# A change to a kernel

A Trainium2 kernel in raw Bass for eight cores. Each change is traced through the code before it is run; then its result is given, and at the end why.

## The inputs

From the reference program:

~~~python
D_MODEL = 2048
BATCH = 4
SEQ = 4096
DEPTH = 1
HEAD_DIM = 128
D_ATTN = D_MODEL // 2
N_ATTN_HEADS = D_ATTN // HEAD_DIM
D_GMLP = D_MODEL - D_ATTN
N_GMLP_HEADS = D_GMLP // HEAD_DIM
D_MIX = D_ATTN + D_GMLP
CHUNK = 128
Q_BLOCK = 128
D_FF = 4 * D_MODEL
EPS = 1e-6
def setup_inputs(seed: int = 0) -> dict:
    key = jax.random.key(seed)
    ks = jax.random.split(key, 20)
    L = DEPTH
    nrm = jax.random.normal
    x = nrm(ks[0], (BATCH, SEQ, D_MODEL), jnp.float32)
    norm_mix_g = 1.0 + 0.02 * nrm(ks[1], (L, D_MODEL), jnp.float32)
    w_qkv = nrm(ks[2], (L, D_MODEL, 3 * D_ATTN), jnp.float32) * D_MODEL ** -0.5
    w_f = nrm(ks[3], (L, D_MODEL, N_ATTN_HEADS), jnp.float32) * 0.1 * D_MODEL ** -0.5
    w_g = nrm(ks[4], (L, D_MODEL, 2 * D_GMLP), jnp.float32) * D_MODEL ** -0.5
    w_in = jnp.concatenate([w_qkv, w_f, w_g], axis=-1)
    b_f = jax.random.uniform(ks[5], (L, N_ATTN_HEADS), jnp.float32, 1.0, 5.0)
    gmlp_ln_g = 1.0 + 0.02 * nrm(ks[6], (L, D_GMLP), jnp.float32)
    gmlp_ln_b = 0.02 * nrm(ks[7], (L, D_GMLP), jnp.float32)
    w_s = nrm(ks[8], (L, N_GMLP_HEADS, CHUNK, CHUNK), jnp.float32) * CHUNK ** -0.5
    b_s = 1.0 + 0.1 * nrm(ks[9], (L, N_GMLP_HEADS, CHUNK), jnp.float32)
    attn_out_g = 1.0 + 0.02 * nrm(ks[10], (L, D_ATTN), jnp.float32)
    gmlp_out_g = 1.0 + 0.02 * nrm(ks[11], (L, D_GMLP), jnp.float32)
    w_out = nrm(ks[12], (L, D_MIX, D_MODEL), jnp.float32) * D_MIX ** -0.5
    norm_ffn_g = 1.0 + 0.02 * nrm(ks[13], (L, D_MODEL), jnp.float32)
    w_ff1 = nrm(ks[14], (L, D_MODEL, D_FF), jnp.float32) * D_MODEL ** -0.5
    w_ff2 = nrm(ks[15], (L, D_FF, D_MODEL), jnp.float32) * D_FF ** -0.5
    norm_final_g = 1.0 + 0.02 * nrm(ks[16], (D_MODEL,), jnp.float32)
    return {"x": x, "norm_mix_g": norm_mix_g, "w_in": w_in, "b_f": b_f,
            "gmlp_ln_g": gmlp_ln_g, "gmlp_ln_b": gmlp_ln_b, "w_s": w_s, "b_s": b_s,
            "attn_out_g": attn_out_g, "gmlp_out_g": gmlp_out_g, "w_out": w_out,
            "norm_ffn_g": norm_ffn_g, "w_ff1": w_ff1, "w_ff2": w_ff2,
            "norm_final_g": norm_final_g}
~~~

## The kernel

This version passes the check below. Parts that the changes do not touch are left out, as marked.

~~~python
import contextlib
import itertools
import numpy as np
import concourse.bass as bass
import concourse.mybir as mybir
from concourse.bass_utils import run_bass_kernel_spmd
F32 = mybir.dt.float32
BF16 = mybir.dt.bfloat16
U8 = mybir.dt.uint8
I32 = mybir.dt.int32
AF = mybir.ActivationFunctionType
ALU = mybir.AluOpType
BIG = 30000.0
EPS = 1e-6
GELU = AF.Gelu_apprx_tanh
DM = 2048
NH = 8
DFF = 8192
NCH = 4
KC = DM // 128
DA = NH * 128
EC = 2 * NH
NOWN = NCH * 512
NTOT = 2 * NOWN
DIN = 5 * DA + NH
NT = 2 * NCH
NBLK = NTOT // 128
NDG = DM // 512
NFG = DFF // 2048
NPG = NH // 4
NQC = NOWN // 512
SCALE = 1.0 / float(np.sqrt(128.0))
ORDER = list(range(NCH, NT)) + list(range(NCH))
class Arena:
    def __init__(self, nc, nbytes):
        self.nc = nc
        slab = nc.alloc_sbuf_tensor("arena", [128, nbytes], U8)
        self.base = nc.lookup_mloc(slab).addr
        self.size = nbytes
        self.off = 0
        self.n = 0
    def alloc(self, name, shape, dtype):
        nb = (4 if dtype == F32 else 2) * int(np.prod(shape[1:]))
        off = (self.off + 31) // 32 * 32
        assert off + nb <= self.size, "SBUF arena overflow at %s: %d + %d > %d" % (name, off, nb, self.size)
        self.n += 1
        t = self.nc.alloc_sbuf_tensor_at("%s_%d" % (name, self.n), list(shape), dtype, offset=self.base + off)
        self.off = off + nb
        return t
class Chain:
    def __init__(self, e, sem):
        self.e, self.sem, self.n = e, sem, 0
    def did(self, ins):
        ins.then_inc(self.sem, 1)
        self.n += 1
    def settle(self):
        self.e.wait_ge(self.sem, self.n)
def build():
    nc = bass.Bass("TRN2", target_bir_lowering=False)
    def din(name, shape):
        return nc.dram_tensor(name, list(shape), F32, kind="ExternalInput").ap()
# ... lines 62 to 67 left out
    w_ff2 = din("w_ff2", [DFF, DM])
    g1col_d = din("g1col", [128, KC])
    g2col_d = din("g2col", [128, KC])
    gfin_d = din("gfin", [1, DM])
    gacol_d = din("gacol", [128, NH])
# ... lines 73 to 78 left out
    out_d = nc.dram_tensor("out", [NOWN, DM], F32, kind="ExternalOutput").ap()
    def dscr(name, shape):
        return nc.dram_tensor(name, list(shape), BF16, kind="Internal").ap()
# ... lines 82 to 84 left out
    F_d = nc.dram_tensor("F_d", [NH, NOWN], F32, kind="Internal").ap()
# ... lines 86 to 93 left out
    def mk_piece(name, src):
        pieces[name] = (dscr("wb_" + name, [128, 16, 512]), src.rearrange("(c p) n -> p c n", p=128))
    out_names = ["out%d" % d for d in range(NDG)]
    for dg in range(NDG):
        mk_piece(out_names[dg], w_out[:, dg * 512:(dg + 1) * 512])
    for fg in range(NFG):
        for fq in range(4):
            c0 = fg * 2048 + fq * 512
# ... lines 102 to 104 left out
    cast_order = out_names + ["ff1_0_%d" % i for i in range(4)]
    for fg in range(NFG):
        if fg + 1 < NFG:
            cast_order += ["ff1_%d_%d" % (fg + 1, i) for i in range(4)]
        cast_order += ["ff2_%d_%d" % (fg, i) for i in range(4)]
# ... lines 110 to 113 left out
    def then_piece(name, by, upto, slot=None):
        if slot is None:
            slot = n_ring[0] % 3
            n_ring[0] += 1
        n_slot[slot] += 1
        ring_order.append((name, slot, n_slot[slot], by, upto))
    def pieces_in_turn(names, by):
        for name in names:
            done[by] += 4
            then_piece(name, by, done[by])
    def pieces_at_once(names, by, at, slot):
        for i, name in enumerate(names):
            then_piece(name, by, done[by] + 13 + i, slot if i == at else None)
        done[by] += 16
    pieces_at_once(out_names, "op", 3, 3)
    for tt in range(NCH):
        pieces_in_turn(["ff1_0_%d" % fq for fq in range(4)], "f1")
        for fg in range(NFG):
            if fg + 1 < NFG:
                pieces_in_turn(["ff1_%d_%d" % (fg + 1, fq) for fq in range(4)], "f1")
            if fg == NFG - 1 and tt + 1 < NCH:
                pieces_in_turn(out_names, "op")
            if fg == NFG - 1 and tt == NCH - 1:
                pieces_at_once(["ff2_%d_%d" % (fg, dg) for dg in range(NDG)], "f2", 2, 4)
            else:
                pieces_in_turn(["ff2_%d_%d" % (fg, dg) for dg in range(NDG)], "f2")
    def out_stage(tt, b):
        return (ost_last if tt == NCH - 1 else ost)[b % 2]
    def by_block(at_once):
        return [(dg, b) for b in range(4) for dg in range(NDG)] if at_once else [(dg, b) for dg in range(NDG) for b in range(4)]
    op_order = [by_block(tt == 0) for tt in range(NCH)]
    f2_order = [[by_block(tt == NCH - 1 and fg == NFG - 1) for fg in range(NFG)] for tt in range(NCH)]
    A = Arena(nc, 207 * 1024)
    ident_f = A.alloc("ident_f", [128, 128], F32)
# ... lines 148 to 152 left out
    par = A.alloc("par", [128, 4], F32)
    g1col = A.alloc("g1col", [128, KC], F32)
    g2col = A.alloc("g2col", [128, KC], F32)
    gacol = A.alloc("gacol", [128, NH], F32)
    ggcol = A.alloc("ggcol", [128, NH], F32)
    bfb = A.alloc("bfb", [128, NH], F32)
    LF = A.alloc("LF", [128, NBLK, NH], F32)
    NEGF = A.alloc("NEGF", [128, NBLK, NH], F32)
    NEGFM = A.alloc("NEGFM", [128, NBLK // 2, NH], F32)
    SSQ = A.alloc("SSQ", [128, 2, NOWN // 128], F32)
    RR = A.alloc("RR", [128, 2, NOWN // 128], F32)
# ... lines 164 to 167 left out
    W = [A.alloc("W%d" % i, [128, KC, 512], BF16) for i in range(4)]
    kst = [A.alloc("kst%d" % i, [128, 4, 512], BF16) for i in range(2)]
    Wf = A.alloc("Wf", [128, KC, NH], BF16)
    hT = [A.alloc("hT%d" % i, [128, KC, 512], BF16) for i in range(4)]
    vst_off = A.off
    vst = A.alloc("vst", [128, NH, 4, 128], BF16)
# ... lines 174 to 201 left out
    TOT = A.alloc("TOT", [128, 2 * NCH, 4, NH], F32)
    Wc = A.alloc("Wc", [128, 2 * NCH, 4, NH], F32)
    CT = A.alloc("CT", [128, 2 * NCH, NH], F32)
    PT = A.alloc("PT", [128, NCH, NH], F32)
    RUN = A.alloc("RUN", [128, NCH, NH], F32)
    BASE = A.alloc("BASE", [128, 2 * NCH, NH], F32)
    OFF = A.alloc("OFF", [128, 2 * NCH, 4, NH], F32)
    FTM = A.alloc("FTM", [128, NBLK // 2, NH], F32)
    FH = A.alloc("FH", [128, 3, NH, NBLK // 2], BF16)
    NTB, NP = 3, 6
# ... lines 212 to 218 left out
    SQ = A.alloc("SQ", [128, 512], F32)
# ... lines 220 to 233 left out
    h_off = A.off
    h2T = A.alloc("h2T", [128, KC, 512], BF16)
    A.off = h_off
    mT = A.alloc("mT", [128, EC, 512], BF16)
# ... lines 238 to 244 left out
    A.off = at_off
    xnb2 = [A.alloc("xnb2_%d" % i, [128, DM], BF16) for i in range(4)]
    A.off = at_off
    ost_last = [A.alloc("ost_last%d" % i, [128, DM], F32) for i in range(2)]
# ... lines 249 to 259 left out
    ps = [nc.alloc_psum_tensor("ps%d" % i, [128, 512], F32) for i in range(8)]
    def psb(i):
        return ps[i][:].bitcast(BF16)
    PS_T, PS_R, PS_F, PS_SQ = (0, 1), (2, 3, 4, 5), 6, 0
# ... lines 264 to 267 left out
    def then_use(kind, t, pi, b):
        by = "D" if kind in "kq" else "A"
        n_by[by] += 1
        use_no[kind, t, pi, b] = len(use_by)
        use_by.append(by)
        use_cnt.append(n_by[by])
# ... lines 274 to 291 left out
    def use_done(kind, t, pi, b):
        return use_no[kind, t, pi, b] + 1
# ... lines 294 to 297 left out
    PS_S, PS_O, PS_L = (2, 3), (4, 5), (6, 7)
    PS_S0 = (0, 1, 2, 3)
    LOOK = 3
# ... lines 301 to 303 left out
    for qi in range(NCH):
        first = len(items)
        for h in range(NH):
            kbs = []
            for j in range(qi):
                kbs += [(0, j * 4 + b, False, None) for b in range(4)]
                kbs += [(1, j * 4 + b, False, None) for b in range(4)]
            kbs += [(1, qi * 4 + b, True, None) for b in range(4)]
            kbs += [(0, qi * 4 + b, False, b) for b in range(4)]
            for n, (ext, s, masked, dg) in enumerate(kbs):
# ... lines 314 to 316 left out
    NI, NU = len(items), NH * NCH
    N0 = tile_items[0][1]
    masks_to = []
    for it in items:
        masks_to.append((masks_to[-1] if masks_to else 0) + (it[6] is not None))
    def geom(it):
        c0 = 0 if it[6] is None else it[6] * 128
        return c0, 512 - c0
    def item_at(qi, k):
        first, n = tile_items[qi]
        return first + k if 0 <= k < n else None
    def unit_ending(qi, k):
        g = item_at(qi, k)
        return items[g][0] if g is not None and unit_last[items[g][0]] == g else None
    def sums_lag(qi):
        return LOOK + (1 if qi == 0 else 2)
    def n_steps(qi):
        return tile_items[qi][1] + sums_lag(qi) + 2
# ... lines 335 to 350 left out
    M_ALL = 2 * (NFG - 1) * 16 + 16
    def m_range(tt):
        return (4 if tt == 0 else 9), M_ALL - 11
    def steps_at(tt, m, j):
        if tt + 1 >= NCH:
            return range(0)
        m0, m1 = m_range(tt)
        if m < m0 or m >= m1:
            return range(0)
        p, n = 3 * (m - m0) + j, 3 * (m1 - m0)
        return range(n_steps(tt + 1) * p // n, n_steps(tt + 1) * (p + 1) // n)
    units_through = {}
    for tt in range(NCH - 1):
        for m in range(M_ALL):
            units_through[tt, m] = [u for j in range(3) for k in steps_at(tt, m, j)
                                    for u in [unit_ending(tt + 1, k - LOOK)] if u is not None]
    with contextlib.ExitStack() as es:
        def sem(name):
            return es.enter_context(nc.semaphore(name))
        s_cast = {name: sem("cast_" + name) for name in cast_order}
        s_const, s_gconst = sem("consts"), sem("gmlp_consts")
        s_w = {name: sem("w_" + name) for name in list(w_slot) + ["f"]}
        s_ring = [sem("ring%d" % i) for i in range(5)]
        s_x = [sem("xin%d" % i) for i in range(2)]
        s_kst = [sem("kst%d" % i) for i in range(2)]
        s_Fd = sem("F_stored")
        s_vst, s_mst = sem("vst"), sem("mst")
        s_uk, s_uv, s_uq, s_uf = [[sem("unit_%s%d" % (k, i)) for i in range(2)] for k in ("k", "v", "q", "f")]
        s_ast = [sem("ast_out%d" % i) for i in range(2)]
        s_gfin, s_mT = sem("gfin"), sem("mT")
        s_x1 = [sem("x1_%d" % i) for i in range(2)]
        s_out = [sem("out%d" % i) for i in range(2)]
        s_pool0, s_cst = sem("pool_consts"), sem("dve_consts")
        s_mm, s_f, s_tr = sem("group_done"), sem("f_done"), sem("transposed")
        s_mix, s_ssq = sem("mixed"), sem("ssq_done")
        s_evD, s_evA, s_fe, s_hT = sem("emptied_dve"), sem("emptied_act"), sem("f_emptied"), sem("hT_ready")
        s_sq, s_xn, s_dv = sem("x_squared"), sem("x_normed"), sem("dve_chain")
        s_vln, s_t1, s_gm, s_sqb, s_mw, s_ssqe = sem("vln"), sem("t1"), sem("gm"), sem("gm_squared"), sem("mst_written"), sem("ssq_emptied")
        s_lfe, s_lfl, s_cum, s_FH = sem("gate_exp"), sem("gate_log"), sem("gate_cum"), sem("FH_ready")
        s_ft, s_fsb = sem("F_transposed"), sem("F_copied")
        s_S, s_T, s_P, s_M, s_PV = sem("S"), sem("T"), sem("P"), sem("P_masked"), sem("PV")
        s_acc, s_sums, s_lnl = sem("P_added"), sem("sums"), sem("ln_sums")
        s_lc, s_an, s_pl, s_SQ, s_astw, s_ssqa = sem("Lc"), sem("an"), sem("pool_chain"), sem("SQ"), sem("ast"), sem("ssqa")
        s_RR = sem("RR")
        s_op, s_ope = sem("outproj"), sem("outproj_added")
        s_f1, s_relu, s_aT = sem("ff1"), sem("relu"), sem("aT")
        s_f2, s_f2e = sem("ff2"), sem("ff2_added")
        s_h2s, s_h2n, s_tr2, s_h2T = sem("x1_squared"), sem("x1_normed"), sem("x1_transposed"), sem("h2T")
        s_fs, s_fo = sem("final_squared"), sem("final_out")
        block = es.enter_context(nc.Block())
        s_done = {"op": s_op, "f1": s_f1, "f2": s_f2}
        N_SSQ = NCH * 4
        def projections_over(e):
            e.wait_ge(s_mm, len(use_by))
            e.wait_ge(s_ssq, N_SSQ)
            e.wait_ge(s_sqb, 2 * N_SSQ)
            e.wait_ge(s_evA, n_by["A"])
            e.wait_ge(s_evD, n_by["D"])
            e.wait_ge(s_mw, 2 * N_SSQ)
            e.wait_ge(s_ssqe, 1)
            for i in range(2):
                e.wait_ge(s_kst[i], 16 * (NT + NCH))
            e.wait_ge(s_vst, 16 * NT)
            e.wait_ge(s_mst, 16 * NCH)
        @block.sync
        def _(e):
            for dst, src in ((par[:, 0:1], par_d[:]), (g1col[:], g1col_d[:]), (g2col[:], g2col_d[:]), (gacol[:], gacol_d[:]),
                             (ggcol[:], ggcol_d[:]), (bfb[:], bf_d[0:1, :].partition_broadcast(128)), (wsTf[:], wsT_d[:])):
                e.dma_start(out=dst, in_=src).then_inc(s_const, 16)
            for n in range(4 * NT):
                tt, b = ORDER[n // 4], n % 4
                src, r0 = (x_own, tt * 512) if tt < NCH else (x_ext, (tt - NCH) * 512)
                if n >= 2:
                    e.wait_ge(s_xn, n - 1)
                e.dma_start(out=xin[n % 2][:], in_=src[r0 + b * 128:r0 + (b + 1) * 128, :]).then_inc(s_x[n % 2], 16)
            e.wait_ge(s_xn, 4 * NT)
            e.wait_ge(s_tr, 8 * NT)
            for dst, src in ((lng_b[:], lng_d[0:1, :].partition_broadcast(128)), (lnb_b[:], lnb_d[0:1, :].partition_broadcast(128)),
                             (bsb[:].rearrange("p h t -> p (h t)"), bs_d[0:1, :].partition_broadcast(128))):
                e.dma_start(out=dst, in_=src).then_inc(s_gconst, 16)
            ring, last = [0], {}
            def fill_ring(upto):
                while ring[0] < min(upto, len(ring_order)):
                    name, slot, n, by, until = ring_order[ring[0]]
                    e.wait_ge(s_cast[name], 16)
                    if slot in last:
                        e.wait_ge(s_done[last[slot][0]], last[slot][1])
                    elif slot == 4:
                        e.wait_ge(s_fo, 4 * (NCH - 1))
                    e.dma_start(out=wring[slot][:], in_=pieces[name][0][:]).then_inc(s_ring[slot], 16)
                    last[slot] = (by, until)
                    ring[0] += 1
            e.wait_ge(s_fsb, 1)
            e.dma_start(out=F_d.rearrange("h (b t) -> (h b) t", t=128), in_=Fsb[:]).then_inc(s_Fd, 16)
            def load_unit(u):
                qi, h, i = u // NH, u % NH, u % 2
                over = 0 if qi == 2 else 1
                if u >= 2:
                    e.wait_ge(s_PV, unit_last[u - 2] + 1)
                if qi >= 2 and h < 2:
                    e.wait_ge(s_fo, 4 * (qi - 1))
                n = (qi + 1) * 512
                e.dma_start(out=KTu[over][i][:, :, 0:n], in_=KTs[h, :, :].rearrange("p (x t) -> p x t", x=2)[:, :, 0:n]).then_inc(s_uk[i], 16)
                e.dma_start(out=Qu[i][:], in_=QTs[h, :, qi * 512:(qi + 1) * 512]).then_inc(s_uq[i], 16)
                e.dma_start(out=Fqb[i][:], in_=F_d[h:h + 1, qi * 512:(qi + 1) * 512].partition_broadcast(128)).then_inc(s_uf[i], 16)
                e.dma_start(out=Vu[over][i][:, :, 0:4 * (qi + 1), :], in_=Vs[h].rearrange("p (x s) d -> p x s d", x=2)[:, :, 0:4 * (qi + 1), :]).then_inc(s_uv[i], 16)
            def load_merged(tt):
                if tt >= 1:
                    e.wait_ge(s_f1, 64 * tt)
                for i in range(2):
                    e.wait_ge(s_ast[i], 16 * (NH // 2) * (tt + 1))
                e.dma_start(out=mT[:], in_=MTs[:, :, tt * 512:(tt + 1) * 512].rearrange("c p t -> p c t")).then_inc(s_mT, 16)
            def load_x1(tt):
                if tt >= 1:
                    e.wait_ge(s_PV, unit_last[NH * (tt + 1) - 1] + 1)
                e.dma_start(out=x1b[tt % 2][:], in_=x_own[tt * 512:(tt + 1) * 512, :].rearrange("(b p) d -> p b d", p=128)).then_inc(s_x1[tt % 2], 16)
            def load_gfin(tt):
                n = tile_items[tt + 1][0] + tile_items[tt + 1][1]
                e.wait_ge(s_PV, n)
                e.wait_ge(s_P, n)
                e.wait_ge(s_acc, n - N0)
                e.dma_start(out=gfin_b[:], in_=gfin_d[0:1, :].partition_broadcast(128)).then_inc(s_gfin, 16)
            e.wait_ge(s_mm, use_done("u", NCH - 1, NPG - 1, 3))
            for i in range(2):
                e.wait_ge(s_kst[i], 16 * (NT + NCH))
            e.wait_ge(s_vst, 16 * NT)
            e.wait_ge(s_Fd, 16)
            load_unit(0)
            load_unit(1)
            projections_over(e)
            load_unit(2)
            load_unit(3)
            load_x1(0)
            for u in range(4, NH):
                load_unit(u)
                fill_ring(u - 3)
            load_unit(NH)
            load_unit(NH + 1)
            load_merged(0)
            pos = 4
            for tt in range(NCH):
                nxt = tt + 1 < NCH
                m0, m1 = m_range(tt)
                fill_ring(pos + 2)
                for m in range(M_ALL):
                    if nxt and tt >= 1 and m == m0 - 4:
                        load_unit(NH * (tt + 1))
                        load_unit(NH * (tt + 1) + 1)
                    if m % 4 == 3:
                        fill_ring(pos + m // 4 + 3)
                    for u in units_through[tt, m] if nxt else ():
                        if (u + 2) // NH == tt + 1:
                            load_unit(u + 2)
                    if nxt and m == m1 + 1:
                        load_x1(tt + 1)
                        load_gfin(tt)
                    if nxt and m == m1 + 4:
                        load_merged(tt + 1)
                pos += M_ALL // 4
                if nxt:
                    fill_ring(pos + 4)
                    pos += 4
                pos += 4
            fill_ring(len(ring_order))
            for i in range(2):
                e.wait_ge(s_out[i], 16 * (2 * NCH))
        @block.tensor
        def _(e):
            ring = [0]
            def piece():
                name, slot, n, by, until = ring_order[ring[0]]
                ring[0] += 1
                e.wait_ge(s_ring[slot], 16 * n)
                return wring[slot]
            def bank_free(n):
                if n >= 4:
                    e.wait_ge(s_evD if use_by[n - 4] == "D" else s_evA, use_cnt[n - 4])
            def x_transpose(oi, b, half):
                n = 8 * oi + 2 * b + half
                e.wait_ge(s_xn, 4 * oi + b + 1)
                if n >= 2:
                    e.wait_ge(s_hT, n - 1)
                for c in range(8):
                    k = half * 8 + c
                    ins = e.transpose(out=psb(PS_T[half])[:, c * 128:(c + 1) * 128], in_=xnb[b][:, k * 128:(k + 1) * 128], identity=ident_b[:])
                ins.then_inc(s_tr, 1)
            def by_feature(kind, t, pi, j, hTt):
                n = use_no[kind, t, pi, j]
                name = "%s%d" % (kind, pi)
                e.wait_ge(s_w[name], 16)
                bank_free(n)
                for c in range(KC):
                    ins = e.matmul(ps[PS_R[n % 4]][:], lhsT=W[w_slot[name]][:, c, j * 128:(j + 1) * 128], rhs=hTt[:, c, :], start=(c == 0), stop=(c == KC - 1))
                ins.then_inc(s_mm, 1)
            def by_token(kind, t, pi, b, hTt):
                n = use_no[kind, t, pi, b]
                name = "%s%d" % (kind, pi)
                e.wait_ge(s_w[name], 16)
                bank_free(n)
                for c in range(KC):
                    ins = e.matmul(ps[PS_R[n % 4]][:], lhsT=hTt[:, c, b * 128:(b + 1) * 128], rhs=W[w_slot[name]][:, c, :], start=(c == 0), stop=(c == KC - 1))
                ins.then_inc(s_mm, 1)
            def mix(g):
                e.wait_ge(s_vln, g + 1)
                for hh in range(2):
                    bank = 7 if hh == 0 else PS_F
                    if g >= 1:
                        e.wait_ge(s_t1, 2 * (g - 1) + hh + 1)
                    for j in range(4):
                        h = hh * 4 + j
                        ins = e.matmul(ps[bank][:, j * 128:(j + 1) * 128], lhsT=vln[g % 2][:, h * 128:(h + 1) * 128], rhs=wsT[:, h, :], start=True, stop=True)
                    ins.then_inc(s_mix, 1)
            def gm_squares(g):
                e.wait_ge(s_sqb, 2 * g + 2)
                for h in range(NH):
                    ins = e.matmul(ps[PS_SQ][:, g:g + 1], lhsT=sqb[:, g % 2, h, :], rhs=ones_b[:, 0:1], start=(h == 0), stop=(h == NH - 1))
                ins.then_inc(s_ssq, 1)
# ... lines 568 to 570 left out
            for oi in range(NT):
# ... lines 572 to 583 left out
                for b in range(4):
                    for c in range(KC):
                        ins = e.matmul(ps[PS_F][:, b * NH:(b + 1) * NH], lhsT=hTt[:, c, b * 128:(b + 1) * 128], rhs=Wf[:, c, :],
                                       start=(c == 0), stop=(c == KC - 1))
                ins.then_inc(s_f, 1)
            for i, (pi, t, j) in enumerate(itertools.product(range(NPG), range(NCH), range(4))):
                by_feature("q", t, pi, j, hT[t])
                if i == 7:
                    e.wait_ge(s_lfl, 1)
                    e.wait_ge(s_hT, 8 * NT)
                    e.matmul(ps[0][:, 0:NBLK * NH], lhsT=tri_f[:], rhs=LF[:].rearrange("p s h -> p (s h)"), start=True, stop=True).then_inc(s_cum, 1)
                    e.matmul(ps[1][:, 0:NBLK * NH], lhsT=ones_f[:], rhs=LF[:].rearrange("p s h -> p (s h)"), start=True, stop=True).then_inc(s_cum, 1)
                if i == 23:
                    e.wait_ge(s_FH, 1)
# ... lines 598 to 617 left out
            def S(g):
                u, n, nkb, ext, s, masked, dg = items[g]
                i, over = u % 2, (0 if u // NH == 2 else 1)
                c0, N = geom(items[g])
                if n == 0:
                    e.wait_ge(s_uk[i], 16 * (u // 2 + 1))
                    e.wait_ge(s_uq[i], 16 * (u // 2 + 1))
                logits_bank_free(s_no["S", g])
                e.matmul(ps[s_bank[s_no["S", g]]][:, 0:N], lhsT=KTu[over][i][:, ext, s * 128:(s + 1) * 128], rhs=Qu[i][:, c0:c0 + N],
                         start=True, stop=True).then_inc(s_S, 1)
            def logits_bank_free(n):
                uses = [k for k in range(n) if s_bank[k] == s_bank[n]]
                if uses:
                    kind, count = s_by[uses[-1]]
                    e.wait_ge(s_T if kind == "S" else s_lnl, count)
            def unit_sums(u):
                e.wait_ge(s_acc, unit_last[u] + 1 - N0)
                logits_bank_free(s_no["L", u])
                e.matmul(ps[s_bank[s_no["L", u]]][:], lhsT=ones_f[:], rhs=acc[u % 2][:], start=True, stop=True).then_inc(s_sums, 1)
            def PV(g):
                u, n, nkb, ext, s, masked, dg = items[g]
# ... lines 639 to 654 left out
                ins.then_inc(s_PV, 1)
            def attn_step(qi, k):
                g = item_at(qi, k)
                if g is not None:
                    S(g)
                u = unit_ending(qi, k - sums_lag(qi))
                if u is not None and qi >= 1:
                    unit_sums(u)
                g = item_at(qi, k - LOOK)
                if g is not None:
                    PV(g)
            def attn_squares(qi):
                e.wait_ge(s_SQ, qi + 1)
                for b in range(4):
                    ins = e.matmul(ps[PS_S[0]][:, b:b + 1], lhsT=SQ[:, b * 128:(b + 1) * 128], rhs=ones_f[:, 0:1], start=True, stop=True)
                ins.then_inc(s_ssqa, 1)
            e.wait_ge(s_evA, n_by["A"])
            e.wait_ge(s_t1, 2 * N_SSQ)
            e.wait_ge(s_ssqe, 1)
            for k in range(n_steps(0)):
                attn_step(0, k)
            attn_squares(0)
            def outproj(tt):
                e.wait_ge(s_mT, 16 * (tt + 1))
                e.wait_ge(s_RR, tt + 1)
                if tt >= 1:
                    e.wait_ge(s_relu, 64 * tt)
                slot = {}
                for i, (dg, b) in enumerate(op_order[tt]):
                    n = 16 * tt + i
                    pa, pg = 2 * (n % 2), 2 * (n % 2) + 1
                    if dg not in slot:
                        slot[dg] = piece()
                    if n >= 2:
                        e.wait_ge(s_ope, n - 1)
                    for c in range(NH):
                        e.matmul(ps[pa][:], lhsT=mT[:, c, b * 128:(b + 1) * 128], rhs=slot[dg][:, c, 0:512], start=(c == 0), stop=(c == NH - 1))
                    for c in range(NH):
                        ins = e.matmul(ps[pg][:], lhsT=mT[:, NH + c, b * 128:(b + 1) * 128], rhs=slot[dg][:, NH + c, 0:512], start=(c == 0), stop=(c == NH - 1))
                    ins.then_inc(s_op, 1)
                    if tt == 0 and dg == NDG - 1 and b >= 1:
                        x1_transpose(0, b - 1, 0)
                        x1_transpose(0, b - 1, 1)
            def x1_transpose(tt, b, half):
                n = 8 * tt + 2 * b + half
                e.wait_ge(s_h2n, 4 * tt + b + 1)
                if n >= 2:
                    e.wait_ge(s_h2T, n - 1)
                for c in range(8):
                    k = half * 8 + c
                    ins = e.transpose(out=psb(4 + half)[:, c * 128:(c + 1) * 128], in_=xnb2[b][:, k * 128:(k + 1) * 128], identity=ident_b[:])
                ins.then_inc(s_tr2, 1)
            def beside(tt, m, c):
                if c in (5, 10, 15):
                    for k in steps_at(tt, m, c // 5 - 1):
                        attn_step(tt + 1, k)
                if c == 15 and tt + 1 < NCH and m == M_ALL - 4:
                    attn_squares(tt + 1)
            def ff1(tt, fg, m0):
                if fg == 0:
                    e.wait_ge(s_h2T, 8 * (tt + 1))
                    e.wait_ge(s_ope, 16 * (tt + 1))
                for fq in range(4):
                    slot = piece()
                    for j in range(4):
                        n = (tt * NFG + fg) * 16 + fq * 4 + j
                        if n >= 2:
                            e.wait_ge(s_relu, n - 1)
                        for c in range(KC):
                            ins = e.matmul(ps[n % 2][:], lhsT=slot[:, c, j * 128:(j + 1) * 128], rhs=h2T[:, c, :], start=(c == 0), stop=(c == KC - 1))
                            if c == KC - 1:
                                ins.then_inc(s_f1, 1)
                            beside(tt, m0 + fq * 4 + j, c)
            def ff2(tt, fg, m0):
                e.wait_ge(s_aT, (tt * NFG + fg + 1) * 16)
                slot = {}
                for i, (dg, b) in enumerate(f2_order[tt][fg]):
                    n = (tt * NFG + fg) * 16 + i
                    if dg not in slot:
                        slot[dg] = piece()
                    if n >= 2:
                        e.wait_ge(s_f2e, n - 1)
                    for c in range(16):
                        ins = e.matmul(ps[6 + n % 2][:], lhsT=aT[fg % 2][:, c, b * 128:(b + 1) * 128], rhs=slot[dg][:, c, 0:512], start=(c == 0), stop=(c == 15))
                        if c == 15:
                            ins.then_inc(s_f2, 1)
                        beside(tt, m0 + i, c)
                    if fg == NFG - 1 and tt + 1 < NCH and 4 <= i < 12:
                        x1_transpose(tt + 1, (i - 4) // 2, (i - 4) % 2)
            outproj(0)
            x1_transpose(0, 3, 0)
            x1_transpose(0, 3, 1)
            for tt in range(NCH):
                ff1(tt, 0, 0)
                for fg in range(NFG):
                    if fg + 1 < NFG:
                        ff1(tt, fg + 1, 16 + 32 * fg)
                    if fg == NFG - 1 and tt + 1 < NCH:
                        outproj(tt + 1)
                    ff2(tt, fg, 32 + 32 * fg)
        @block.scalar
        def _(e):
            def x_square(oi, b):
                n = 4 * oi + b
                e.wait_ge(s_x[n % 2], 16 * (n // 2 + 1))
                if n >= 1:
                    e.wait_ge(s_sq, n)
                e.activation(out=junk[:], in_=xin[n % 2][:], func=AF.Square, accum_out=st4[:, b:b + 1]).then_inc(s_sq, 1)
            n_kst = [0]
            def store_kst(dst, tile, pi):
                n = n_kst[0]
                n_kst[0] += 1
                e.wait_ge(s_evD, 4 * (n + 1))
                e.dma_start(out=dst[pi * 4:(pi + 1) * 4, :, tile * 512:(tile + 1) * 512].rearrange("h p t -> p h t"), in_=kst[n % 2][:]).then_inc(s_kst[n % 2], 16)
            def from_bank(kind, t, pi, b, out, func):
                n = use_no[kind, t, pi, b]
                e.wait_ge(s_mm, n + 1)
                bank = ps[PS_R[n % 4]][:]
                e.activation(out=out, in_=bank.rearrange("p (h d) -> p h d", d=128) if kind == "v" else bank, func=func).then_inc(s_evA, 1)
            def gm_square(g):
                if g >= 2:
                    e.wait_ge(s_ssq, g - 1)
                for hh in range(2):
                    e.wait_ge(s_gm, 2 * g + hh + 1)
                    e.activation(out=sqb[:, g % 2, hh * 4:(hh + 1) * 4, :], in_=t1[hh][:], func=AF.Square).then_inc(s_sqb, 1)
            for b in range(4):
                x_square(0, b)
            for oi, tt in enumerate(ORDER):
                nxt = oi + 1 < NT
                for pi in range(NPG):
                    if nxt:
                        x_square(oi + 1, 2 * pi)
                        x_square(oi + 1, 2 * pi + 1)
# ... lines 788 to 802 left out
            def u_gelu(t, i):
                if t >= 2 and i == 0:
                    e.wait_ge(s_gm, 8 * (t - 1))
                from_bank("u", t, i // 4, i % 4, uT[t % 2][:, i, :], GELU)
            def gm_store(t):
                e.wait_ge(s_mw, 8 * (t + 1))
                e.dma_start(out=MTs[NH:2 * NH, :, t * 512:(t + 1) * 512].rearrange("h p t -> p h t"), in_=mst[:]).then_inc(s_mst, 16)
# ... lines 810 to 861 left out
            def unit_store(u):
                qi, h = u // NH, u % NH
                e.wait_ge(s_astw, u + 1)
                e.dma_start(out=MTs[h, :, qi * 512:(qi + 1) * 512], in_=ast[u % 2][:]).then_inc(s_ast[u % 2], 16)
# ... lines 866 to 868 left out
            def x1_square(tt):
                for b in range(4):
                    e.wait_ge(s_ope, 16 * tt + op_order[tt].index((NDG - 1, b)) + 1)
                    if tt >= 1:
                        e.wait_ge(s_aT, 64 * tt)
                    if tt >= 2:
                        e.wait_ge(s_fs, 4 * (tt - 1))
                    if b >= 1:
                        e.wait_ge(s_h2s, 4 * tt + b)
                    e.activation(out=junk2[:], in_=x1b[tt % 2][:, b, :], func=AF.Square, accum_out=st8[:, b:b + 1]).then_inc(s_h2s, 1)
            def beside(tt, m, j):
                if tt + 1 < NCH and m == m_range(tt)[1] + 2 and j == 0:
                    unit_store(NH * (tt + 2) - 1)
                for k in steps_at(tt, m, j):
                    attn_step(tt + 1, k)
            def relu(tt, fg, m0):
# ... lines 885 to 888 left out
                for i in range(16):
                    if tt >= 1 and fg == 0 and 1 <= i <= 4:
                        out_store(tt - 1, i - 1)
                    n = (tt * NFG + fg) * 16 + i
                    beside(tt, m0 + i, 0)
                    beside(tt, m0 + i, 1)
# ... lines 895 to 899 left out
            def final_square(tt, b):
                e.wait_ge(s_f2e, 64 * tt + 48 + f2_order[tt][NFG - 1].index((NDG - 1, b)) + 1)
                if b >= 1:
                    e.wait_ge(s_fs, 4 * tt + b)
                elif tt + 1 < NCH:
                    e.wait_ge(s_h2s, 4 * tt + 8)
                else:
                    e.wait_ge(s_aT, 64 * NCH)
                e.activation(out=junk2[:], in_=x1b[tt % 2][:, b, :], func=AF.Square, accum_out=st8[:, 8 + b:9 + b]).then_inc(s_fs, 1)
            def out_store(tt, b):
                e.wait_ge(s_fo, 4 * tt + b + 1)
                r0 = tt * 512 + b * 128
                e.dma_start(out=out_d[r0:r0 + 128, :], in_=out_stage(tt, b)[:]).then_inc(s_out[b % 2], 16)
            x1_square(0)
            for tt in range(NCH):
                for fg in range(NFG):
                    relu(tt, fg, 0 if fg == 0 else 32 * fg - 16)
                    if fg >= 1:
# ... lines 918 to 927 left out
        def _(e):
# ... lines 929 to 948 left out
            def x_norm(oi, b):
                n = 4 * oi + b
                e.wait_ge(s_sq, n + 1)
                own.did(e.tensor_scalar(out=st4[:, b:b + 1], in0=st4[:, b:b + 1], scalar1=1.0 / DM, scalar2=EPS, op0=ALU.mult, op1=ALU.add))
                own.settle()
                rsqrt(st4[:, 4 + b:5 + b], st4[:, b:b + 1], 1, None)
                if oi >= 1:
                    e.wait_ge(s_tr, 8 * (oi - 1) + 2 * b + 2)
                e.tensor_scalar(out=xnb[b][:], in0=xin[n % 2][:], scalar1=st4[:, 4 + b:5 + b], scalar2=None, op0=ALU.mult).then_inc(s_xn, 1)
            def hT_from_psum(oi):
                for b in range(4):
                    for half in range(2):
                        e.wait_ge(s_tr, 8 * oi + 2 * b + half + 1)
                        e.tensor_tensor(out=hT[oi % 4][:, half * 8:half * 8 + 8, b * 128:(b + 1) * 128],
                                        in0=psb(PS_T[half])[:, 0:1024].rearrange("p (c t) -> p c t", c=8),
                                        in1=g1col[:, half * 8:half * 8 + 8].unsqueeze(2).to_broadcast([128, 8, 128]), op=ALU.mult).then_inc(s_hT, 1)
            n_kst = [0]
            def to_kst(kind, t, pi, j):
                k = n_kst[0] // 4
                n_kst[0] += 1
                if k >= 2 and j == 0:
                    e.wait_ge(s_kst[k % 2], 16 * (k // 2))
                n = use_no[kind, t, pi, j]
                e.wait_ge(s_mm, n + 1)
                e.tensor_copy(out=kst[k % 2][:, j, :], in_=ps[PS_R[n % 4]][:]).then_inc(s_evD, 1)
# ... lines 974 to 980 left out
            e.tensor_scalar(out=par[:, 2:3], in0=par[:, 0:1], scalar1=-1.0, scalar2=BIG, op0=ALU.add, op1=ALU.mult).then_inc(s_cst, 1)
            e.tensor_tensor(out=wsT[:], in0=wsTf[:], in1=tri_f[:].unsqueeze(1).to_broadcast([128, NH, 128]), op=ALU.mult).then_inc(s_cst, 1)
            e.wait_ge(s_cst, 7)
            for b in range(4):
                x_norm(0, b)
            hT_from_psum(0)
            for oi, tt in enumerate(ORDER):
# ... lines 988 to 995 left out
                e.tensor_tensor(out=LF[:, tt * 4:(tt + 1) * 4, :], in0=ps[PS_F][:, 0:4 * NH].rearrange("p (b h) -> p b h", b=4),
                                in1=bfb[:].unsqueeze(1).to_broadcast([128, 4, NH]), op=ALU.add).then_inc(s_fe, 1)
            def gates():
                own.did(e.memset(Wc[:, :, 0, :], 0.0))
# ... lines 1000 to 1018 left out
                own.settle()
                own.did(e.tensor_tensor(out=OFF[:], in0=Wc[:], in1=BASE[:].unsqueeze(2).to_broadcast([128, 2 * NCH, 4, NH]), op=ALU.add))
                own.settle()
                own.did(e.scalar_tensor_tensor(out=NEGF[:].rearrange("p s h -> p (s h)"), in0=ps[0][:, 0:NBLK * NH], scalar=-1.0,
# ... lines 1023 to 1063 left out
            def gate_u(g):
# ... lines 1065 to 1082 left out
                for hh in range(2):
                    e.wait_ge(s_gm, 2 * g + hh + 1)
                    e.tensor_tensor(out=mst[:, hh * 4:(hh + 1) * 4, b * 128:(b + 1) * 128], in0=t1[hh][:],
                                    in1=ggcol[:, hh * 4:(hh + 1) * 4].unsqueeze(2).to_broadcast([128, 4, 128]), op=ALU.mult).then_inc(s_mw, 1)
            e.wait_ge(s_gconst, 48)
            e.wait_ge(s_Fd, 16)
# ... lines 1089 to 1121 left out
            def attn_scale(qi):
                e.wait_ge(s_ssqa, qi + 1)
                src = RR0[:, 0, qi * 4:(qi + 1) * 4]
                own.did(e.tensor_scalar(out=src, in0=ps[PS_S[0]][:, 0:4], scalar1=1.0 / DA, scalar2=EPS, op0=ALU.mult, op1=ALU.add))
                own.settle()
                rsqrt(RR[:, 0, qi * 4:(qi + 1) * 4], src, 4, s_RR)
            for k in range(n_steps(0)):
                attn_step(0, k)
            attn_scale(0)
            def beside(tt, m, j):
                for k in steps_at(tt, m, j):
                    attn_step(tt + 1, k)
            def outproj_add(tt):
                x1 = x1b[tt % 2]
                e.wait_ge(s_x1[tt % 2], 16 * (tt // 2 + 1))
                e.wait_ge(s_RR, tt + 1)
                for i, (dg, b) in enumerate(op_order[tt]):
                    n = 16 * tt + i
                    pa, pg = 2 * (n % 2), 2 * (n % 2) + 1
                    bi = tt * 4 + b
                    xs = x1[:, b, dg * 512:(dg + 1) * 512]
                    e.wait_ge(s_op, n + 1)
                    own.did(e.scalar_tensor_tensor(out=xs, in0=ps[pa][:], scalar=RR[:, 0, bi:bi + 1], in1=xs, op0=ALU.mult, op1=ALU.add))
                    own.settle()
                    e.scalar_tensor_tensor(out=xs, in0=ps[pg][:], scalar=RR[:, 1, bi:bi + 1], in1=xs, op0=ALU.mult, op1=ALU.add).then_inc(s_ope, 1)
                    if tt == 0 and b >= 1:
                        if dg == 0:
                            x1_scale(0, b - 1, 1)
                        if dg == 1:
                            x1_norm(0, b - 1)
                        if b >= 2 and dg >= 2:
                            h2T_from_psum(0, b - 2, dg - 2)
            def x1_scale(tt, b, n):
                e.wait_ge(s_h2s, 4 * tt + b + n)
                own.did(e.tensor_scalar(out=st8[:, b:b + n], in0=st8[:, b:b + n], scalar1=1.0 / DM, scalar2=EPS, op0=ALU.mult, op1=ALU.add))
                own.settle()
                rsqrt(st8[:, 4 + b:4 + b + n], st8[:, b:b + n], n, None)
            def x1_norm(tt, b):
                if b == 0 and tt >= 1:
                    e.wait_ge(s_f2, (tt * NFG - 1) * 16)
                e.tensor_scalar(out=xnb2[b][:], in0=x1b[tt % 2][:, b, :], scalar1=st8[:, 4 + b:5 + b], scalar2=None, op0=ALU.mult).then_inc(s_h2n, 1)
            def h2T_from_psum(tt, b, half):
                e.wait_ge(s_tr2, 8 * tt + 2 * b + half + 1)
                e.tensor_tensor(out=h2T[:, half * 8:half * 8 + 8, b * 128:(b + 1) * 128],
                                in0=psb(4 + half)[:, 0:1024].rearrange("p (c t) -> p c t", c=8),
                                in1=g2col[:, half * 8:half * 8 + 8].unsqueeze(2).to_broadcast([128, 8, 128]), op=ALU.mult).then_inc(s_h2T, 1)
            def square(tt, fg, i):
                n = (tt * NFG + fg) * 16 + i
                e.wait_ge(s_relu, n + 1)
                e.tensor_tensor(out=aT[fg % 2][:, i, :], in0=rtmp[n % 2][:], in1=rtmp[n % 2][:], op=ALU.mult).then_inc(s_aT, 1)
            def squares(tt, fg, m0):
                if fg == 1 and tt >= 1:
                    for i in range(2):
                        e.wait_ge(s_out[i], 16 * 2 * tt)
                if fg >= 2:
                    e.wait_ge(s_f2, (tt * NFG + fg - 1) * 16)
                for i in range(16):
                    beside(tt, m0 + i, 0)
                    if i >= 1:
                        square(tt, fg, i - 1)
                    if tt >= 1 and fg == 0 and i < 4:
                        final_out(tt - 1, i)
                    beside(tt, m0 + i, 1)
                    beside(tt, m0 + i, 2)
                square(tt, fg, 15)
            def ff2_add(tt, fg, m0):
                x1 = x1b[tt % 2]
                for i, (dg, b) in enumerate(f2_order[tt][fg]):
                    n = (tt * NFG + fg) * 16 + i
                    xs = x1[:, b, dg * 512:(dg + 1) * 512]
                    for j in range(3):
                        beside(tt, m0 + i, j)
                    e.wait_ge(s_f2, n + 1)
                    e.tensor_tensor(out=xs, in0=ps[6 + n % 2][:], in1=xs, op=ALU.add).then_inc(s_f2e, 1)
                    if tt + 1 < NCH and m0 + i == M_ALL - 3:
                        attn_scale(tt + 1)
                    if fg == NFG - 1 and tt + 1 < NCH:
                        if i == 0:
                            x1_scale(tt + 1, 0, 4)
                        elif i < 5:
                            x1_norm(tt + 1, i - 1)
                        elif i < 13:
                            h2T_from_psum(tt + 1, (i - 5) // 2, (i - 5) % 2)
                    if fg == NFG - 1 and tt == NCH - 1 and b >= 1:
                        if dg == 0:
                            final_scale(tt, b - 1, 1)
                        elif dg == 1:
                            final_out(tt, b - 1)
            def final_scale(tt, b, n):
                e.wait_ge(s_fs, 4 * tt + b + n)
                own.did(e.tensor_scalar(out=st8[:, 8 + b:8 + b + n], in0=st8[:, 8 + b:8 + b + n], scalar1=1.0 / DM, scalar2=EPS, op0=ALU.mult, op1=ALU.add))
                own.settle()
                rsqrt(st8[:, 12 + b:12 + b + n], st8[:, 8 + b:8 + b + n], n, None)
            def final_out(tt, b):
                if b == 0 and tt + 1 < NCH:
                    e.wait_ge(s_f2, 64 * (tt + 1))
                    e.wait_ge(s_gfin, 16 * (tt + 1))
                if b >= 2:
                    e.wait_ge(s_out[b % 2], 16 * (2 * tt + 1))
                e.scalar_tensor_tensor(out=out_stage(tt, b)[:], in0=x1b[tt % 2][:, b, :], scalar=st8[:, 12 + b:13 + b], in1=gfin_b[:], op0=ALU.mult,
                                       op1=ALU.mult).then_inc(s_fo, 1)
            outproj_add(0)
            for half in range(2):
                h2T_from_psum(0, 2, half)
            x1_scale(0, 3, 1)
            x1_norm(0, 3)
            for half in range(2):
                h2T_from_psum(0, 3, half)
            for tt in range(NCH):
                squares(tt, 0, 0)
                for fg in range(NFG):
                    if fg + 1 < NFG:
                        squares(tt, fg + 1, 16 + 32 * fg)
                    if fg == NFG - 1 and tt + 1 < NCH:
                        outproj_add(tt + 1)
                    ff2_add(tt, fg, 32 + 32 * fg)
                if tt + 1 < NCH:
                    final_scale(tt, 0, 4)
            final_scale(NCH - 1, 3, 1)
            final_out(NCH - 1, 3)
        @block.gpsimd
        def _(e):
            own = Chain(e, s_pool0)
            own.did(e.memset(ones_f[:], 1.0))
# ... lines 1246 to 1249 left out
            def load_w(name):
                if name in w_after:
                    e.wait_ge(s_mm, w_after[name])
                e.dma_start(out=W[w_slot[name]][:], in_=proj_src[name]).then_inc(s_w[name], 16)
            n_cast = [0]
            def cast_next():
                name = cast_order[n_cast[0]]
                if n_cast[0] >= 2:
                    e.wait_ge(s_cast[cast_order[n_cast[0] - 2]], 16)
                n_cast[0] += 1
                e.dma_start(out=pieces[name][0][:], in_=pieces[name][1]).then_inc(s_cast[name], 16)
            def cast(count, after, every):
                for i in range(count):
                    e.wait_ge(s_mm, after + i * every)
                    cast_next()
# ... lines 1265 to 1325 left out
def make_in_maps(x, norm_mix_g, w_in, b_f, gmlp_ln_g, gmlp_ln_b, w_s, b_s, attn_out_g, gmlp_out_g, w_out,
                 norm_ffn_g, w_ff1, w_ff2, norm_final_g):
    f = lambda a: np.ascontiguousarray(np.asarray(a, dtype=np.float32))
    B = x.shape[0]
    col = lambda v, n: f(np.asarray(v).reshape(n, 128).T)
    shared = {
        "w_in": f(w_in[0]), "w_out": f(w_out[0]), "w_ff1": f(w_ff1[0]), "w_ff2": f(w_ff2[0]),
        "g1col": col(norm_mix_g[0], KC), "g2col": col(norm_ffn_g[0], KC), "gfin": f(np.asarray(norm_final_g).reshape(1, DM)),
        "gacol": col(attn_out_g[0], NH), "ggcol": col(gmlp_out_g[0], NH),
        "lng": f(np.asarray(gmlp_ln_g[0]).reshape(1, -1)), "lnb": f(np.asarray(gmlp_ln_b[0]).reshape(1, -1)),
        "bs": f(np.asarray(b_s[0]).reshape(1, -1)), "bf": f(np.asarray(b_f[0]).reshape(1, -1)),
# ... lines 1337 to 1348 left out
def gather_out(results, B):
    out = np.empty((B, 2 * NCH, 512, DM), np.float32)
    for c in range(2 * B):
        b, p = divmod(c, 2)
        out[b, p::2] = np.asarray(results[c]["out"]).reshape(NCH, 512, DM)
    return out.reshape(B, 2 * NCH * 512, DM)
_NC_CACHE = {}
def kernel(**inputs):
    x = np.asarray(inputs["x"])
    B = x.shape[0]
    assert x.shape == (4, 4096, 2048)
    if "nc" not in _NC_CACHE:
        _NC_CACHE["nc"] = build()
    nc = _NC_CACHE["nc"]
    maps = make_in_maps(**inputs)
    res = run_bass_kernel_spmd(nc, maps, core_ids=list(range(2 * B)))
    return gather_out(res.results, B)
~~~

## The check

Each version is built for the chip and then run in the instruction-level simulator with its race detector on. The run must end, and the outputs must be finite and agree with the reference within bounds. A version can fail by a data race, a semaphore race, a deadlock, NaN or inf, wrong values, a read of memory that it has not written, or a refusal by the build. The simulator fills memory that was never written with NaN and refuses most reads of bytes that still belong to an earlier tile.

## Change 1, to the kernel above

~~~diff
--- before.py
+++ after.py
@@ -396,6 +396,7 @@
         s_f1, s_relu, s_aT = sem("ff1"), sem("relu"), sem("aT")
         s_f2, s_f2e = sem("ff2"), sem("ff2_added")
         s_h2s, s_h2n, s_tr2, s_h2T = sem("x1_squared"), sem("x1_normed"), sem("x1_transposed"), sem("h2T")
+        s_h2d = sem("x1_turned")
         s_fs, s_fo = sem("final_squared"), sem("final_out")
         block = es.enter_context(nc.Block())
         s_done = {"op": s_op, "f1": s_f1, "f2": s_f2}
@@ -460,6 +461,11 @@
                 for i in range(2):
                     e.wait_ge(s_ast[i], 16 * (NH // 2) * (tt + 1))
                 e.dma_start(out=mT[:], in_=MTs[:, :, tt * 512:(tt + 1) * 512].rearrange("c p t -> p c t")).then_inc(s_mT, 16)
+            def turn_x1(tt, b):
+                e.wait_ge(s_h2n, 4 * tt + b + 1)
+                if b == 0:
+                    e.wait_ge(s_op, 16 * (tt + 1))
+                e.dma_start(out=h2T[:, :, b * 128:(b + 1) * 128], in_=xnb2[b][:], transpose=True).then_inc(s_h2d, 16)
             def load_x1(tt):
                 if tt >= 1:
                     e.wait_ge(s_PV, unit_last[NH * (tt + 1) - 1] + 1)
@@ -508,7 +514,9 @@
                         load_merged(tt + 1)
                 pos += M_ALL // 4
                 if nxt:
-                    fill_ring(pos + 4)
+                    fill_ring(pos + 7)
+                    for b in range(4):
+                        turn_x1(tt + 1, b)
                     pos += 4
                 pos += 4
             fill_ring(len(ring_order))
@@ -693,11 +701,11 @@
                         ins = e.matmul(ps[pg][:], lhsT=mT[:, NH + c, b * 128:(b + 1) * 128], rhs=slot[dg][:, NH + c, 0:512], start=(c == 0), stop=(c == NH - 1))
                     ins.then_inc(s_op, 1)
                     if tt == 0 and dg == NDG - 1 and b >= 1:
-                        x1_transpose(0, b - 1, 0)
-                        x1_transpose(0, b - 1, 1)
-            def x1_transpose(tt, b, half):
-                n = 8 * tt + 2 * b + half
-                e.wait_ge(s_h2n, 4 * tt + b + 1)
+                        x1_transpose(b - 1, 0)
+                        x1_transpose(b - 1, 1)
+            def x1_transpose(b, half):
+                n = 2 * b + half
+                e.wait_ge(s_h2n, b + 1)
                 if n >= 2:
                     e.wait_ge(s_h2T, n - 1)
                 for c in range(8):
@@ -739,11 +747,9 @@
                         if c == 15:
                             ins.then_inc(s_f2, 1)
                         beside(tt, m0 + i, c)
-                    if fg == NFG - 1 and tt + 1 < NCH and 4 <= i < 12:
-                        x1_transpose(tt + 1, (i - 4) // 2, (i - 4) % 2)
             outproj(0)
-            x1_transpose(0, 3, 0)
-            x1_transpose(0, 3, 1)
+            x1_transpose(3, 0)
+            x1_transpose(3, 1)
             for tt in range(NCH):
                 ff1(tt, 0, 0)
                 for fg in range(NFG):
@@ -1165,6 +1171,10 @@
                 e.tensor_tensor(out=h2T[:, half * 8:half * 8 + 8, b * 128:(b + 1) * 128],
                                 in0=psb(4 + half)[:, 0:1024].rearrange("p (c t) -> p c t", c=8),
                                 in1=g2col[:, half * 8:half * 8 + 8].unsqueeze(2).to_broadcast([128, 8, 128]), op=ALU.mult).then_inc(s_h2T, 1)
+            def h2T_scale(tt, b):
+                e.wait_ge(s_h2d, 16 * (4 * (tt - 1) + b + 1))
+                col = h2T[:, :, b * 128:(b + 1) * 128]
+                e.tensor_tensor(out=col, in0=col, in1=g2col[:].unsqueeze(2).to_broadcast([128, KC, 128]), op=ALU.mult).then_inc(s_h2T, 2)
             def square(tt, fg, i):
                 n = (tt * NFG + fg) * 16 + i
                 e.wait_ge(s_relu, n + 1)
@@ -1200,8 +1210,8 @@
                             x1_scale(tt + 1, 0, 4)
                         elif i < 5:
                             x1_norm(tt + 1, i - 1)
-                        elif i < 13:
-                            h2T_from_psum(tt + 1, (i - 5) // 2, (i - 5) % 2)
+                        elif i in (7, 9, 11, 13):
+                            h2T_scale(tt + 1, (i - 7) // 2)
                     if fg == NFG - 1 and tt == NCH - 1 and b >= 1:
                         if dg == 0:
                             final_scale(tt, b - 1, 1)
~~~

### Trace

1. The hunks in order.
 (a) A new semaphore `s_h2d`.
 (b) `turn_x1(tt, b)` on the sync engine: a transposing DMA from `xnb2[b]` [128, 2048] bf16 to `h2T[:, :, b*128:(b+1)*128]` [128, 16, 128], adding 16 to `s_h2d`.
 (c) At each tile end except the last, `fill_ring(pos + 4)` becomes `fill_ring(pos + 7)`, followed by four `turn_x1(tt + 1, b)`.
 (d) `x1_transpose` loses its tile argument and serves tile 0 only (PSUM banks 4 and 5, `s_tr2`, `s_h2T`).
 (e) The PE transposes inside `ff2` go.
 (f) `h2T_scale(tt, b)` on the vector engine scales `h2T` columns in place by `g2col` and adds 2 to `s_h2T`.
 (g) `ff2_add` calls it at i = 7, 9, 11, 13 in place of `h2T_from_psum` at i = 5 to 12.

2. Counts on `s_h2T`. Tile 0 still makes eight increments of 1 through `h2T_from_psum(0, ...)`. Tiles 1 to 3 make four increments of 2, so tile T ends at 8 * (T + 1). `ff1` waits `e.wait_ge(s_h2T, 8 * (tt + 1))`: 8, 16, 24, 32. The constant matches. In `x1_transpose`, n runs 0 to 7 and waits reach 6, all within tile 0. An increment of 2 on a vector instruction departs from the Trainium skill's key constraint that compute semaphores go by 1; no printed line shows the builder enforcing it, so this stays a residual risk.

3. Is the ring fill now a deadlock? M_ALL = 2 * 3 * 16 + 16 = 112, so `pos` goes from 4 to 32 in tile 0. Entries 32 to 35 are the four out pieces, 36 to 39 are `ff2_3_0` to `ff2_3_3`. `fill_ring(39)` issues through entry 38. With three rotating slots, entry 38 waits for the use of entry 35, the last out piece, meaning `s_op` = 32. PE's `outproj(1)` reaches that through `s_ope` from `outproj_add(1)`, which precedes `ff2_add(0, 3)` on the vector engine. None of it waits for a turn. This closes.

4. Can the turns be reached with piece 39 still unloaded? `f2_order[0][3]` is dg-major, so i = 0 to 3 use dg 0 and i = 4 uses dg 1. `x1_norm(1, 0..3)` run at i = 1 to 4, after `e.wait_ge(s_f2, n + 1)`. Pieces 36 and 37 suffice. The four turns then issue, the sync engine goes round to `fill_ring(pos + 2)` with `pos` = 40, and entry 39 loads after dg 0 has been used. The vector engine's waits at i = 7, 9 and 11 need dg 1 and dg 2 only; i = 13 needs dg 3, loaded after turn 3 was issued. No cycle.

5. Does the turn write `h2T` while something else reads it? `h2T` and `mT` share `h_off`. `turn_x1(1, 0)` waits `e.wait_ge(s_op, 16 * (tt + 1))` = 32, the end of `outproj(1)`, so every read of `mT` is over. PE matmuls complete in program order, which also covers the earlier `ff1(0, ...)` reads. Later turns follow that wait on the same sequencer. The next `load_merged(2)` waits `s_f1` at 128, after `ff1(1)` has read the scaled data. Ordered.

6. Who reuses `xnb2`? It starts at `at_off`, where the lines for its neighbours are left out; the printed wait `e.wait_ge(s_f2, (tt * NFG - 1) * 16)` shows that it replaces data of the ff2 before the last, so presumably `aT[0]`. The removed PE transposes used to order the reads before `squares(1, 0)`. Now `h2T_scale(1, 3)` waits for 64 on `s_h2d`, and `squares(1, 0)` comes later on the vector engine. The total 64 needs all sixteen increments from each of four DMAs, so all reads are over. This closes for the last wait only.

7. Are the removed PSUM uses needed by others? Banks 4 and 5 lose writers and readers at tile ends. The dropped waits are `s_h2n`, `s_h2T` and `s_tr2` on those banks; no other printed instruction relied on them, since attention of tile 1 is over by M_ALL - 4. Parts of `PV` and `unit_out` are unseen, but fewer accesses add no conflict.

8. Is the transposing DMA legal? It is issued from SP, so HWDGE; 2-byte dtype; 128 partitions, a multiple of 16; destination SBUF; column offsets b * 256 bytes, 32-byte multiples given the arena's alignment. All transposes come from one stream, so the Trainium skill's corruption hazard between transposing streams does not arise. The skill does not say how a [128, 2048] source maps to a [128, 16, 128] destination; the intended reading is `h2T[p, c, t] = xnb2[t, c*128+p]`, which fits what PE wrote. A refusal remains possible but is not shown.

9. Does each intermediate wait on `s_h2d` mean its own DMA? The issue side for T = 1: turn 0 waits `s_h2n` 5 and `s_op` 32, turn 1 waits 6, turn 2 waits 7, turn 3 waits 8. None waits on `s_h2d`, nor on anything following an earlier turn's completion. The wait side: `h2T_scale(1, b)` waits `16 * (4 * (tt - 1) + b + 1)`: 16 at i = 7, 32 at i = 9, 48 at i = 11, 64 at i = 13. `s_h2n` has its fourth increment at i = 4, before the first of those waits, so all four turns may be in flight together.

10. Consequence. Each DMA adds 16 in pieces, one per participating engine or up front by the sequencer. By the Trainium skill's account of two DMAs in flight on one semaphore, early engine completions of the later can fill the count for the earlier. Example: turn 0 has 15 of its 16 and turn 1 has 1; the sum is 16, and `h2T_scale(1, 0)` starts with part of its column block not landed. Issue order on SP does not help, because completion there is not FIFO. The wait for 16 can be met by different increments. Tiles 2 and 3 repeat it at 80 to 112 and 144 to 176.

11. Is there some printed order that saves it? The i = 5 and 6 adds wait only on `s_f2`, from PE, which no longer waits on the turns. Nothing there observes `s_h2d`. Contrast the double-buffered loads, such as `s_x[n % 2]`: at most one load per semaphore is outstanding, because `s_xn` gates the reload. The turns have no such gate. The stale read of `h2T` and the in-place write against a late landing are the data side of the same fault.

12. In-place scale: `in0` and `out` are the same bf16 pattern, `in1` a broadcast fp32 column, both in SBUF from partition 0. Legal, with exact overlap element by element.

13. Weighing. Ring order, `mT` overlap, `xnb2` reuse and `s_h2T` totals close. The fault met first is the shared `s_h2d` with up to four transposes in flight and waits at 16, 32 and 48. It stands on every schedule as an unordered set of increments, and the race detector is expected to report the wait at i = 7 of tile 0's last ff2 as a semaphore race. A build refusal of the 3-D transpose destination is the next possibility.

Verdict before the run: it fails with a semaphore race (chance of passing: 12 in 100).

### Result

The version failed with a semaphore race.

~~~text
SemaphoreRace: DVE (I-27276) waits for semaphore $229 x1_turned >= 16, which can be met by SP (I-467) (incremented it to 16) and also by SP (I-473) (incremented it to 64): on hardware the wait may pass after either.
~~~

## Trying a fix

Steps 9 and 10 found this: DVE's wait for x1_turned >= 16 is `h2T_scale(1, 0)`, and SP's I-467 and I-473, reaching 16 and 64, are two of the four ungated turns. Giving each turn in flight its own semaphore lets each scale wait for its own turn alone; that keeps all four in flight.

~~~diff
--- before.py
+++ after.py
@@ -397,5 +397,5 @@
         s_f2, s_f2e = sem("ff2"), sem("ff2_added")
         s_h2s, s_h2n, s_tr2, s_h2T = sem("x1_squared"), sem("x1_normed"), sem("x1_transposed"), sem("h2T")
-        s_h2d = sem("x1_turned")
+        s_h2d = [sem("x1_turned%d" % i) for i in range(4)]
         s_fs, s_fo = sem("final_squared"), sem("final_out")
         block = es.enter_context(nc.Block())
@@ -466,5 +466,5 @@
                 if b == 0:
                     e.wait_ge(s_op, 16 * (tt + 1))
-                e.dma_start(out=h2T[:, :, b * 128:(b + 1) * 128], in_=xnb2[b][:], transpose=True).then_inc(s_h2d, 16)
+                e.dma_start(out=h2T[:, :, b * 128:(b + 1) * 128], in_=xnb2[b][:], transpose=True).then_inc(s_h2d[b], 16)
             def load_x1(tt):
                 if tt >= 1:
@@ -1173,5 +1173,5 @@
                                 in1=g2col[:, half * 8:half * 8 + 8].unsqueeze(2).to_broadcast([128, 8, 128]), op=ALU.mult).then_inc(s_h2T, 1)
             def h2T_scale(tt, b):
-                e.wait_ge(s_h2d, 16 * (4 * (tt - 1) + b + 1))
+                e.wait_ge(s_h2d[b], 16 * tt)
                 col = h2T[:, :, b * 128:(b + 1) * 128]
                 e.tensor_tensor(out=col, in0=col, in1=g2col[:].unsqueeze(2).to_broadcast([128, KC, 128]), op=ALU.mult).then_inc(s_h2T, 2)
~~~

Turn (tt, b) raises only `s_h2d[b]`, to 16 * tt. The next turn on it waits for `s_h2n` at 4 * (tt + 1) + b + 1, raised by the vector engine after `h2T_scale(tt, b)` has waited, so no later increment can fill that count. All four waits still precede `squares(tt, 0)`. Three more semaphores are needed; number $229 suggests that they fit in 256. Wrong values from the 3-D transpose layout, possibly hidden so far, are the larger risk. Chance of passing: 80 in 100.

The patched version passed the check.

The pass confirms that one semaphore per b cures the fault: a wait for 16 * tt on `s_h2d[b]` can be met only once turn (tt, b) has added its full 16. For the check, it also clears the forecast's layout risk and shows that the three extra semaphores fit. All four turns may still be in flight, so no overlap is given up, only three semaphores. The patched version was not run on a chip.

## Why change 1 failed

The rule that decides the case is the Trainium skill's, on DMA engines: a DMA's 16 is up to sixteen separate increments, and two DMAs in flight on one semaphore can fill each other's count. Before the change, `s_tr2` was raised by one after each PE transpose group, in program order. A chip could be harmed: the scale could read and rewrite columns of `h2T` before the transpose had landed.

The trace in hindsight. The trace's forecast was right. Steps 9 and 10 decided it, and step 11's contrast with `s_x[n % 2]` holds.

Step 6 guessed that `xnb2` overlays `aT[0]`; the layout lines are left out. Step 7 leaned on partly unseen attention code. The pass of the patched version settles two doubts for the check: the increment of 2 (step 2) and the [128, 16, 128] transpose destination (step 8) are both in it and accepted. On a chip: not run.

To carry over. When several DMAs raise one semaphore, take each wait on it and look at the DMAs whose increments it does not count. Each of these must be ordered after the wait, or after all the increments that the wait counts. If one is ordered after neither, its increments can meet the wait while a counted DMA has not landed.
